# A change to a kernel

A Trainium2 kernel in Tile. Each change is traced through the code before it is run; then its result is given, and at the end why.

## The inputs

From the reference program:

~~~python
D_MODEL = 1024
BATCH = 1
SEQ = 512
DEPTH = 1
N_META = 16
SSM_WIDTH = D_MODEL // 2
SSM_GROUP = 16
SSM_GROUPS = SSM_WIDTH // SSM_GROUP
SSM_STATE = 64
MLSTM_WIDTH = D_MODEL // 2
MLSTM_HEADS = 4
MLSTM_HEAD_DIM = MLSTM_WIDTH // MLSTM_HEADS
MLSTM_CHUNK = 64
QK_CONV = 4
FFN_DIM = 2816
FFN_CONV = 3
NORM_EPS = 1e-6
PAD_LOG_INPUT_GATE = -1e4
IN_WIDTHS = (SSM_WIDTH, MLSTM_WIDTH, MLSTM_WIDTH, MLSTM_WIDTH, MLSTM_WIDTH, MLSTM_HEADS, MLSTM_HEADS, D_MODEL, D_MODEL)
IN_SPLITS = tuple(int(s) for s in np.cumsum(IN_WIDTHS)[:-1])
N_IN = int(sum(IN_WIDTHS))
HEAD_DIM = 64
N_HEADS = D_MODEL // HEAD_DIM
N_MOBA = N_HEADS // 4
N_FOX = (N_HEADS - N_MOBA) // 2
N_DIL = N_HEADS - N_MOBA - N_FOX
N_ALIBI = N_MOBA + N_DIL
MOBA_BLOCK = 256
MOBA_TOPK = 3
MOBA_QCHUNK = 32
FOX_QBLOCK = 128
DIL_PAIRS = ((128, 1), (512, 4), (2048, 16))
DIL_BLOCK = 128
D_FF = 4 * D_MODEL
QKV_COLS = 3 * D_MODEL
FOX_GATE_COLS = N_FOX * HEAD_DIM
W_MOBA = N_MOBA * HEAD_DIM
EPS = 1e-6
def setup_inputs(seed=0):
    out = dict(first_inputs(seed))
    for name, value in second_inputs(seed + 1).items():
        if name != "x":
            out[name + "_2"] = value
    return out
def setup_inputs(seed=0):
    import zlib
    import numpy as np
    out = dict(_drawn_inputs(seed))
    spreads = {}
    factors = {'g_mix_post': 3.292,
     'ssm_lambda_re': 8.0,
     'b_qk_conv': 4.444,
     'g_head_norm': 3.896,
     'g_ffn_pre': 3.214,
     'g_ffn_post': 4.757,
     'b_ffn_conv': 4.746,
     'attn_norm_2': 5.109,
     'b_forget_2': 3.489,
     'q_gain_2': 8.0,
     'k_gain_2': 8.0,
     'out_gain_2': 6.346,
     'mlp_norm_2': 4.356}
    for name, (base, spread) in spreads.items():
        noise = np.random.default_rng([zlib.crc32(name.encode()), seed]).standard_normal(out[name].shape)
        drawn = base * np.exp(spread * noise) if base else spread * noise
        out[name] = __import__('jax').numpy.asarray(drawn.astype(out[name].dtype))
    for name, factor in factors.items():
        out[name] = (out[name] * factor).astype(out[name].dtype)
    return out
~~~

## The kernel

This version passes the check below. Parts that the changes do not touch are left out, as marked.

~~~python
import math
from contextlib import ExitStack
import numpy as np
import concourse.bass as bass
import concourse.tile as tile
from concourse import mybir
from concourse._compat import with_exitstack
F = mybir.dt.float32
R = mybir.dt.float32r
I32 = mybir.dt.int32
AF = mybir.ActivationFunctionType
OP = mybir.AluOpType
PSUM = bass.MemoryType.PSUM
D = 1024
L = 528
S = 512
HF = 258
EPS = 1e-6
NEG = -1e30
G, NP, GH, NCH = 32, 64, 16, 66
VEC = {}
_n = 0
# ... lines 23 to 30 left out
NVEC = _n
# ... lines 32 to 37 left out
    def cols(a):
        a = a.reshape(-1)
        return a.reshape(-1, 128).T
    vec = np.zeros((128, NVEC), f4)
    def put(name, a):
        b, e = VEC[name]
        vec[: a.shape[0], b : b + a.shape[1]] = a
# ... lines 45 to 67 left out
    def tiles(w):
        k, m = w.shape
        return w.reshape(k // 128, 128, m // 128, 128).transpose(2, 1, 0, 3).reshape(m // 128, 128, k)
# ... lines 71 to 88 left out
    def tok(w):
        return w.reshape(8, 128, 256).transpose(1, 0, 2).reshape(128, 2048)
# ... lines 91 to 100 left out
    mult = ((off <= 128).astype(int) + (off % 4 == 0) + (off % 16 == 0)) * (off >= 0)
# ... lines 102 to 107 left out
OUT_SHAPE = (8, 128, S)
class Core:
    def __init__(self, tc, ctx, I, O, dbg=False):
# ... lines 111 to 114 left out
        self.cp = ctx.enter_context(tc.tile_pool(name="const", bufs=1))
        self.wp = ctx.enter_context(tc.tile_pool(name="weights", bufs=2))
        self.xp = ctx.enter_context(tc.tile_pool(name="xn", bufs=1))
        self.sp = ctx.enter_context(tc.tile_pool(name="small", bufs=2))
        self.ones = self.cp.tile([128, 1], F, name="ones")
        nc.vector.memset(self.ones, 1.0)
        self.vec = self.cp.tile([128, NVEC], F, name="vec")
        nc.scalar.dma_start(self.vec, I["vec"])
        warm = self.cp.tile([128, 1], F, name="warm")
        nc.scalar.activation(warm, self.ones, AF.Square)
        self.idn = self.cp.tile([128, 128], F, name="idn")
# ... lines 126 to 128 left out
        self.m4 = self.cp.tile([128, 128], F, name="m4")
        self.mB = self.cp.tile([16, 128], F, name="mB")
# ... lines 131 to 134 left out
        self.xh = self.xp.tile([128, 8, L], R, name="xh")
        self.xl = self.xp.tile([128, 8, L], R, name="xl")
    def dump(self, name, hi, lo=None):
        if not self.dbg or "dbg_" + name not in self.O:
            return
        o = self.O["dbg_" + name]
        self.nc.sync.dma_start(o[0], hi.bitcast(F) if lo is not None else hi)
        if lo is not None:
            self.nc.sync.dma_start(o[1], lo.bitcast(F))
    def v(self, name, c=0, n=1, p=128):
        b = VEC[name][0]
        return self.vec[:p, b + c : b + c + n]
    def split_w(self, src, n, eng=None):
        nc = self.nc
        self.wi += 1
        wp = self.wpx if self.wpx is not None and self.wi % 2 else self.wp
        raw = self.wp.tile([128, 1024], F, name="wr", tag="wr", bufs=3)
        nc.sync.dma_start(raw[:, :n], src)
        hi = wp.tile([128, 1024], R, name="wh", tag="wh", bufs=2)
        nc.scalar.copy(hi[:, :n], raw[:, :n])
        lo = wp.tile([128, 1024], R, name="wl", tag="wl", bufs=2)
        (eng or nc.vector).tensor_sub(lo[:, :n], raw[:, :n], hi[:, :n].bitcast(F))
        return hi.rearrange("p (k m) -> p k m", m=128), lo.rearrange("p (k m) -> p k m", m=128)
    def mm3(self, outs, w, kt, xh, xl, first=True, last=True):
        hi, lo = w
        for k in range(kt):
            for t, (a, x) in enumerate(((hi, xh), (hi, xl), (lo, xh))):
                for p, o in enumerate(outs):
                    self.nc.tensor.matmul(o, a[:, k, :], x(k, p), start=first and k == 0 and t == 0,
                                          stop=last and k == kt - 1 and t == 2)
    def rsqrt(self, v, n, out=None):
        nc, sp = self.nc, self.sp
        i = sp.tile([128, n], I32, name="rs_i", tag=f"rs_i{n}")
        nc.vector.tensor_scalar(i, v.bitcast(I32), 1, None, op0=OP.logical_shift_right)
        nc.vector.tensor_scalar(i, i, -1, 0x5F3759DF, op0=OP.mult, op1=OP.add)
        h = sp.tile([128, n], F, name="rs_h", tag=f"rs_h{n}")
        nc.vector.tensor_scalar_mul(h, v, -0.5)
        y = i.bitcast(F)
        a = sp.tile([128, n], F, name="rs_a", tag=f"rs_a{n}")
        for it in range(3):
# ... lines 175 to 177 left out
            y2 = out if last and out is not None else sp.tile([128, n], F, name="rs_y", tag=f"rs_y{n}")
            nc.vector.scalar_tensor_tensor(y2, a, 1.5, y, op0=OP.add, op1=OP.mult)
            y = y2
        return y
    def tok_rstd(self, ps, acc, starts, scale=1.0 / D):
        nc, n = self.nc, len(starts)
        for i, a in enumerate(acc):
            self.tok_sum(ps, a, starts, i == 0, i == len(acc) - 1)
        return self.tok_finish(ps, n, scale)
    def tok_sum(self, ps, a, starts, first, last):
        for j, s in enumerate(starts):
            self.nc.tensor.matmul(ps[:, j : j + 1], a[:, s : s + 128], self.ones, start=first and j == 0,
                                  stop=last, skip_group_check=True)
    def tok_finish(self, ps, n, scale=1.0 / D):
        nc = self.nc
        v = self.sp.tile([128, n], F, name="ms", tag=f"ms{n}")
        nc.vector.tensor_scalar(v, ps[:, :n], scale, EPS, op0=OP.mult, op1=OP.add)
        return self.rsqrt(v, n)
    def bcast_cols(self, cols, placed):
        for j, o in placed:
            self.nc.tensor.transpose(o, cols[:, j : j + 1].to_broadcast([128, 128]), self.idn)
    def exp_small(self, x, n):
        nc, sp = self.nc, self.sp
        def t(nm, d=F):
            return sp.tile([128, n], d, name=nm, tag=f"{nm}{n}", bufs=1)
# ... lines 203 to 217 left out
        nc.vector.scalar_tensor_tensor(o, p, 1.0, e.bitcast(F), op0=OP.add, op1=OP.mult)
        return o
HEADTOK = (14, 270)
def mixer(c):
    nc, tc, I = c.nc, c.tc, c.I
    V, A, P = nc.vector, nc.scalar, nc.gpsimd
    xh, xl = c.xh, c.xl
    with ExitStack() as ctx:
        mp = ctx.enter_context(tc.tile_pool(name="mix", bufs=1))
        pd, pm = c.pd, c.pm
        def dense_ps():
            return pd.tile([128, 2, 512], F, name="d", tag="d")
        def misc():
            return pm.tile([128, 512], F, name="m", tag="m")
        hp = ctx.enter_context(tc.tile_pool(name="heads", bufs=1))
        dr = ctx.enter_context(tc.tile_pool(name="restack", bufs=2, space=bass.MemoryType.DRAM))
        fctx = ctx.enter_context(ExitStack())
        fs = fctx.enter_context(tc.tile_pool(name="front", bufs=1))
        ssm = Ssm(c, hp, fs, misc, dr)
        with tc.tile_pool(name="xin", bufs=7, side="right") as xi:
            xts = []
            for k in range(8):
                xt = xi.tile([128, L], F, name="xt")
# ... lines 241 to 246 left out
            for k in range(8):
                sq = xi.tile([128, L], F, name="sq", tag="sq" if k % 4 else f"acc{k}", bufs=2 if k % 4 else 1)
# ... lines 249 to 254 left out
        rstd = mp.tile([128, L], F, name="rstd")
        rst2 = mp.tile([128, 2, HF], F, name="rst2")
# ... lines 257 to 263 left out
        rstd2v = rstd.rearrange("p (a b) -> p a b", a=2)
        def proj_full(idx, eng=None):
            w = c.split_w(I["w1"][idx], 1024, eng)
            ps = dense_ps()
            c.mm3([ps[:, 0, :264], ps[:, 1, :264]], w, 8,
                  lambda k, p: xh[:, k, 264 * p : 264 * p + 264], lambda k, p: xl[:, k, 264 * p : 264 * p + 264])
            return ps
        def proj_part(src, n=1024, a=None, b=None):
            w = c.split_w(src, n)
            ps = dense_ps()
            if a is None:
                fa = lambda k, p: xh[:, k, HEADTOK[p] : HEADTOK[p] + HF]
                fb = lambda k, p: xl[:, k, HEADTOK[p] : HEADTOK[p] + HF]
            else:
                fa, fb = (lambda k, p: a[:, k, p]), (lambda k, p: b[:, k, p])
            c.mm3([ps[:, 0, :HF], ps[:, 1, :HF]], w, n // 128, fa, fb)
            return ps
        fs2 = fctx.enter_context(tc.tile_pool(name="front2", bufs=1))
# ... lines 282 to 286 left out
        for m in range(4):
            ps = proj_full(m, P)
            u = fs2.tile([128, 8, NCH], F, name="u", tag="sa", bufs=2)
# ... lines 290 to 309 left out
        bp = bctx.enter_context(tc.tile_pool(name="yb", bufs=1))
        ybh = bp.tile([128, 4, 2, HF], R, name="ybh")
        ybl = bp.tile([128, 4, 2, HF], R, name="ybl")
        cctx = ctx.enter_context(ExitStack())
        ml.cp = cctx.enter_context(tc.tile_pool(name="core", bufs=1))
        ml.consts()
        yctx = ctx.enter_context(ExitStack())
        yp = yctx.enter_context(tc.tile_pool(name="ya", bufs=1, side="right"))
        ya = hp.tile([128, 2, 4, 2, HF], R, name="ya", tag="A17")
        yah, yal = ya[:, 0], ya[:, 1]
        mgh = hp.tile([128, 8, 2, HF], R, name="mgh", tag="B18")
        mgl = [None] * 8
        def glu():
# ... lines 323 to 329 left out
            for m in range(4):
                ps = proj_part(I["wglu"][m], 512, yah, yal)
                sg = yp.tile([128, 2, HF], F, name="sg", tag="sg", bufs=2)
# ... lines 333 to 342 left out
        def merge(m):
            sig = []
            for j in range(2):
                ps = proj_part(I["w1"][20 + 2 * m + j])
                sg = hp.tile([128, 2, HF], F, name=f"sg{j}", tag="sig", bufs=6)
# ... lines 348 to 356 left out
            mgl[m] = hp.tile([128, 2, HF], R, name="mgl", tag="qkv", bufs=8)
# ... lines 358 to 377 left out
        c.x1 = y = c.ctx.enter_context(tc.tile_pool(name="resid", bufs=1, side="right")).tile(
            [128, 8, 2, HF], F, name="x1")
        c.wpx = c.fctx.enter_context(tc.tile_pool(name="fweights", bufs=2, side="right"))
        op = ctx.enter_context(tc.tile_pool(name="merge", bufs=2))
        post = PostNorm(c, op, 2 * HF)
# ... lines 383 to 391 left out
        for m in range(8):
            xr = op.tile([128, 2, HF], F, name="xr", tag="xr", bufs=4)
            for p in range(2):
                nc.sync.dma_start(xr[:, p], I["hT"][m][:, HEADTOK[p] : HEADTOK[p] + HF])
            t = op.tile([128, 2, HF], F, name="pt", tag="pt", bufs=2)
# ... lines 397 to 402 left out
        rr = c.xp.tile([128, 2, HF], F, name="ffn_rstd", tag="rrow")
# ... lines 404 to 410 left out
    return rr
def weave(gens, side=None, extra=()):
    n = len(gens) - len(extra)
    live, once = list(gens[:n]), list(gens[n:])
    while live or once:
        for g in list(live):
            if next(g, live) is live:
                live.remove(g)
        if side is not None:
            next(side, None)
        if once:
            next(once.pop(0))
class SumSq:
    def __init__(self, c, pool, n, count):
        self.c, self.pool, self.n, self.count, self.k = c, pool, n, count, 0
        self.parts = []
    def add(self, y, a=1):
        c = self.c
        if self.k == 0:
            sq = self.pool.tile([128, self.n], F, name="nacc", tag="nacc", bufs=1)
        else:
            sq = self.pool.tile([128, self.n], F, name="nsq", tag="nsq", bufs=2)
        c.nc.scalar.activation(sq if a == 1 else sq.rearrange("p (a b) -> p a b", a=a), y, AF.Square)
        if self.k in (0, self.count - 1):
            self.parts.append(sq)
        else:
            c.nc.gpsimd.tensor_add(self.parts[0], self.parts[0], sq)
        self.k += 1
class PostNorm(SumSq):
    def __init__(self, c, pool, n, count=8):
        super().__init__(c, pool, n, count)
    def finish(self, ps, outs, scale=1.0 / D):
        c = self.c
        n = self.n
        starts = (0, 128, 256, 384) if n == 512 else (0, 128, 256, 384, 388)
        cols = c.tok_rstd(ps, self.parts, starts, scale)
        if n == 512:
            c.bcast_cols(cols, [(j, outs[0][:, 128 * j : 128 * j + 128]) for j in range(4)])
        else:
            c.bcast_cols(cols, [(0, outs[0][:, 0:128]), (1, outs[0][:, 128:256]), (2, outs[0][:, 256:384])])
            c.bcast_cols(cols, [(j, outs[1][:, s - 256 : s - 128]) for j, s in ((2, 256), (3, 384), (4, 388))])
        return cols
class PreNorm(SumSq):
    def __init__(self, c, pool, n, g):
        super().__init__(c, pool, n, 8)
        self.g = g
    def split(self, k, x):
        c, n = self.c, self.n
        nc = c.nc
        h, l = (t[:, k, :n].rearrange("p (a b) -> p a b", a=2) for t in (c.xh, c.xl))
        nc.scalar.activation(h, x, AF.Copy, scale=c.v(self.g, k))
        nc.vector.scalar_tensor_tensor(l, x, c.v(self.g, k), h.bitcast(F), op0=OP.mult, op1=OP.subtract)
        self.add(x, 2)
    def finish(self, ps, starts):
        return self.c.tok_rstd(ps, self.parts, starts)
class Ssm:
    def __init__(self, c, pool, front, misc, dram):
        self.c, self.ss, self.misc, self.dr = c, front, misc, dram
        self.hp = pool
        ss = front
        self.rb = ss.tile([128, 2, G, GH], F, name="ssm_b", tag="t4", bufs=2)
        self.rc = ss.tile([128, 2, G, GH], F, name="ssm_c")
        self.CA = pool.tile([128, G, 9, GH], F, name="CA", tag="B18")
        self.X = pool.tile([128, NCH, 2, G], F, name="X", tag="A17")
        self.Yi = pool.tile([128, G, NCH], F, name="Yi")
        self.AR = pool.tile([128, 2, G], F, name="AR")
        self.AI = pool.tile([128, 2, G], F, name="AI")
        self.U, self.ws = {}, {}
    def pads(self):
        ss, dram = self.ss, self.dr
        z = ss.tile([GH, 896], F, name="z", tag="t4", bufs=2)
        self.c.nc.vector.memset(z, 0.0)
        self.kd = []
        for i in range(2):
            kd = dram.tile([GH, 1920], F, name="kd", tag=f"kd{i}", bufs=1)
            self.c.nc.scalar.dma_start(kd[:, :896], z)
            self.kd.append(kd)
    def load(self):
        nc, I = self.c.nc, self.c.I
        nc.sync.dma_start(self.rb.rearrange("p a g h -> p a (g h)"), I["ssm"][:, 0:2])
        nc.sync.dma_start(self.rc.rearrange("p a g h -> p a (g h)"), I["ssm"][:, 2:4])
    def t32(self, nm, n=G, dt=F):
        return self.ss.tile([128, n], dt, name=nm, tag=f"sm{n}", bufs=13)
    def coeffs(self):
        c, nc, ss = self.c, self.c.nc, self.ss
        V, A = nc.vector, nc.scalar
# ... lines 497 to 520 left out
        pr = ss.tile([128, 9, G], F, name="pr")
        pi = ss.tile([128, 9, G], F, name="pi")
# ... lines 523 to 526 left out
        for lo, n in ((1, 1), (2, 2), (4, 4)):
# ... lines 528 to 531 left out
            m1 = ss.tile([128, 4, G], F, name="m1", tag="cm", bufs=2)
# ... lines 533 to 535 left out
            m2 = ss.tile([128, 4, G], F, name="m2", tag="cm", bufs=2)
# ... lines 537 to 556 left out
        self.BB1 = ss.tile([128, G, GH], F, name="BB1")
        self.BB2 = ss.tile([128, G, GH], F, name="BB2")
        m3 = ss.tile([128, G, GH], F, name="m3", tag="m34")
        def bc(x):
            return x.unsqueeze(2).to_broadcast([128, G, GH])
# ... lines 562 to 564 left out
        m4 = ss.tile([128, G, GH], F, name="m4", tag="m34")
# ... lines 566 to 570 left out
        self.pis = ss.tile([128, 9, G], F, name="pis")
# ... lines 572 to 576 left out
    def powers(self):
        V = self.c.nc.vector
        t = self.fs2.tile([128, 2, 9, G], F, name="cpow", tag="ws", bufs=2)
        self.prs, self.pin = t[:, 0], t[:, 1]
        for o, x, a in ((self.prs, self.pr, self.c.v("sgn")), (self.pin, self.pi, -1.0)):
            V.tensor_scalar_mul(o.rearrange("p e g -> p (e g)"), x.rearrange("p e g -> p (e g)"), a)
    def table(self, eng, out, tmp, x1, x2, p1, p2, gs, e0, ne):
        n = 8
        shp = [128, n, ne, GH]
        def xb(x):
            return x[:, gs : gs + n].unsqueeze(2).to_broadcast(shp)
        def pb(p):
            return p[:, e0 : e0 + ne, gs : gs + n].rearrange("p e g -> p g e").unsqueeze(3).to_broadcast(shp)
        eng.tensor_tensor(tmp, xb(x2), pb(p2), op=OP.mult)
        eng.tensor_tensor(out, xb(x1), pb(p1), op=OP.mult)
        eng.tensor_tensor(out, out, tmp, op=OP.add)
    def prep(self, m, u, eng):
        c, nc, ss, misc = self.c, self.c.nc, self.ss, self.misc
        V, A, P = nc.vector, nc.scalar, nc.gpsimd
        gs = 8 * m
        U = self.U[m] = self.hp.tile([128, 8, NCH], F, name="U", tag="qkv", bufs=8)
        ud = self.dr.tile([8, 128, NCH], F, name="ud", tag="ud")
        nc.scalar.dma_start(ud.rearrange("r p c -> p r c"), u)
        nc.scalar.dma_start(U.rearrange("p g c -> p (g c)"), ud.rearrange("r (h g) c -> (r h) (g c)", g=8))
        wt = (ss.tile([128, 8, 8, GH], F, name="wt", tag="t4", bufs=2) if eng is V else
              self.fs2.tile([128, 8, 8, GH], F, name="wt", tag="tm", bufs=1))
        tmp = (ss if eng is V else self.fs2).tile([128, 8, 8, GH], F, name="tmp", tag="tt" if eng is V else "kt", bufs=1)
        self.table(eng, wt, tmp, self.BB1, self.BB2, self.pr, self.pis, gs, 0, 8)
        ws = self.fs2.tile([128, 8, 128], F, name="ws", tag="ws", bufs=2)
# ... lines 606 to 612 left out
    def inputs(self, m):
        c, nc, misc = self.c, self.c.nc, self.misc
        A = nc.scalar
# ... lines 616 to 622 left out
            def view(b, e):
                return ps[b:e, : 4 * NCH].rearrange("p (g c) -> p g c", c=NCH)
            def xv(b, e, s):
                return self.X[b:e, :, s, g0 : g0 + 4].rearrange("p c g -> p g c")
# ... lines 627 to 629 left out
    def ctable(self, m):
        tmp = self.ss.tile([128, 8, 9, GH], F, name="tmp", tag="t4", bufs=2)
        self.table(self.c.nc.vector, self.CA[:, 8 * m : 8 * m + 8], tmp, self.rc[:, 0], self.rc[:, 1], self.prs, self.pin,
                   8 * m, 0, 9)
    def kernel(self, m):
        c, nc, ss, misc = self.c, self.c.nc, self.ss, self.misc
        V, A, P = nc.vector, nc.scalar, nc.gpsimd
        gs = 8 * m
        U = self.U[m]
        ca = self.CA[:, gs : gs + 8]
        self.ctable(m)
        kt = self.fs2.tile([GH, 128, 8], F, name="kt", tag="kt", bufs=1)
# ... lines 642 to 648 left out
        dm = self.fs2.tile([GH, GH, 8], F, name="dm")
# ... lines 650 to 654 left out
        tm = self.fs2.tile([128, 128, 8], F, name="tm", tag="tm", bufs=1)
# ... lines 656 to 663 left out
    def recur(self):
        P, X = self.c.nc.gpsimd, self.X
        for k in range(1, NCH - 1):
            a = self.hp.tile([128, 2, G], F, name="ra", tag="ra", bufs=2)
            b = self.hp.tile([128, 2, G], F, name="rb", tag="rb", bufs=2)
            P.tensor_tensor(a, self.AR, X[:, k - 1], op=OP.mult)
            P.tensor_tensor(b, self.AI, X[:, k - 1, ::-1], op=OP.mult)
            P.tensor_tensor(a, a, X[:, k], op=OP.add)
            P.tensor_tensor(X[:, k], a, b, op=OP.add)
    def back(self, yp):
        c, nc, misc = self.c, self.c.nc, self.misc
        V, A = nc.vector, nc.scalar
        yas = yp.tile([128, 4, L], F, name="yas")
        for m in range(4):
            gs = 8 * m
            ys = yp.tile([128, 8, NCH], F, name="ys", tag="ys")
# ... lines 680 to 688 left out
            yt = yp.tile([128, 8, NCH], F, name="yt", tag="yt")
            yd = self.dr.tile([8, 128, NCH], F, name="yd", tag="ud")
# ... lines 691 to 696 left out
class Mlstm:
    TS = (0, 128, 256, 384, 400)
    SS = (0, 128, 256, 384, 512)
    PO = (0, 528, 928, 1200, 1344)
    def __init__(self, c, pool, misc, rstd, proj_full, proj_part, rst2):
        self.c, self.hd, self.misc, self.rstd, self.rst2 = c, pool, misc, rstd, rst2
        self.proj_full, self.proj_part = proj_full, proj_part
        self.ready = {}
    def gates(self, pg):
        c, nc, hd, misc = self.c, self.c.nc, self.hd, self.misc
        V, A, P = nc.vector, nc.scalar, nc.gpsimd
        raw = hd.tile([128, 8, 8], F, name="wgr")
        nc.scalar.dma_start(raw.rearrange("p k m -> p (k m)"), c.I["wg"])
        hi = c.wp.tile([128, 8, 128], R, name="wgh", tag="wh", bufs=2)
# ... lines 711 to 720 left out
        self.f = f = hd.tile([4, L], F, name="f", tag="h2", bufs=3)
        self.li = li = hd.tile([4, L], F, name="li", tag="qkv", bufs=8)
# ... lines 723 to 726 left out
    def rows(self, fs2):
        c, nc, hd, misc = self.c, self.c.nc, self.hd, self.misc
        V, A, P = nc.vector, nc.scalar, nc.gpsimd
        def row(nm):
            return hd.tile([4, L], F, name=nm, tag="h2", bufs=3)
        f, li = (fs2.tile([4, L], F, name=nm, tag="sa", bufs=2) for nm in ("f2", "li2"))
# ... lines 733 to 737 left out
        B = hd.tile([4, L], F, name="B", tag="qkv", bufs=8)
        V.tensor_tensor_scan(B, lf, lf, 0.0, op0=OP.add, op1=OP.bypass)
        V.tensor_sub(li, li, B)
        cm = hd.tile([4, L], F, name="cm")
        V.tensor_tensor_scan(cm, li, li, 0.0, op0=OP.max, op1=OP.max)
# ... lines 743 to 752 left out
        self.Ac = hd.tile([128, 5, 4], F, name="Ac")
# ... lines 754 to 756 left out
        self.em = hd.tile([128, 5, 4], F, name="em")
        A.activation(self.em.rearrange("p i h -> p (i h)"), ps[:, 32:52], AF.Exp, scale=-1.0)
    def consts(self):
        c, nc, cp = self.c, self.c.nc, self.cp
        self.Vt = cp.tile([128, 5, 132], F, name="Vt")
        nc.vector.memset(self.Vt[:, :, 128:129], 1.0)
        self.m4, self.mB = c.m4, c.mB
    def conv(self, ps, ch, out):
        c, nc, hd = self.c, self.c.nc, self.hd
        V, A, P = nc.vector, nc.scalar, nc.gpsimd
        cv = hd.tile([128, 3 + L], F, name="cv", tag="h2", bufs=3)
        V.memset(cv[:, :3], 0.0)
        V.tensor_mul(cv[:, 3:].rearrange("p (a b) -> p a b", a=2), ps[:, :, :264],
                     self.rstd.rearrange("p (a b) -> p a b", a=2))
        y = hd.tile([128, L], F, name="cy", tag="h2", bufs=3)
        A.activation(y, cv[:, 3:], AF.Identity, scale=c.v("w_qk", 4 * ch + 3), bias=c.v("b_qk", ch))
        for i in (2, 1, 0):
            V.scalar_tensor_tensor(y, cv[:, i : i + L], c.v("w_qk", 4 * ch + i), y, op0=OP.mult, op1=OP.add)
        A.activation(out, y, AF.Silu)
    def proj(self, h):
        c, nc, hd = self.c, self.c.nc, self.hd
        V, A = nc.vector, nc.scalar
        q = hd.tile([128, L], F, name="q", tag="qkv", bufs=8)
        self.conv(self.proj_full(4 + 4 * h), h, q)
        yield
        k = hd.tile([128, L], F, name="k", tag="qkv", bufs=8)
# ... lines 783 to 785 left out
        v = hd.tile([128, L], F, name="v", tag="qkv", bufs=8)
# ... lines 787 to 790 left out
        sg = hd.tile([128, 2, HF], F, name="so", tag="sig", bufs=6)
# ... lines 792 to 794 left out
    def core(self, h, ybh, ybl):
        c, nc, hd, cp, misc = self.c, self.c.nc, self.hd, self.cp, self.misc
        V, A = nc.vector, nc.scalar
# ... lines 798 to 805 left out
        nb = cp.tile([128, L], F, name="nb", tag="nb", bufs=1)
        nm = cp.tile([128, 640], F, name="nm", tag="nm", bufs=1)
# ... lines 808 to 817 left out
        Pt = cp.tile([128, 1472], F, name="Pt", tag="Pt", bufs=1)
        sc = 128.0 ** -0.5
        for i in range(5):
            s, t0 = self.SS[i], (128 * i if i < 4 else 400)
            n, w = min(128, L - s), L - t0
            d = cp.tile([128, L], F, name="dw", tag="dw", bufs=2)
# ... lines 824 to 843 left out
        msn = hd.tile([128, 5], F, name="msn", tag="c5", bufs=8)
        den = hd.tile([128, 5], F, name="den", tag="c5", bufs=8)
        hb = cp.tile([128, 5, 128], F, name="hb", tag="hb", bufs=1)
# ... lines 847 to 851 left out
        r = hd.tile([128, 5], F, name="rr", tag="c5", bufs=8)
# ... lines 853 to 855 left out
        w2 = hd.tile([128, 5], F, name="w2", tag="c5", bufs=8)
# ... lines 857 to 873 left out
def c_log_sigmoid(c, row, f, n):
    V, A = c.nc.vector, c.nc.scalar
    e, w = row("ls_e"), row("ls_w")
    V.scalar_tensor_tensor(e, f, -1.0, f, op0=OP.mult, op1=OP.min)
    A.activation(e, e, AF.Exp)
    V.tensor_scalar_add(w, e, 1.0)
    V.scalar_tensor_tensor(e, w, -1.0, e, op0=OP.add, op1=OP.subtract)
    A.activation(w, w, AF.Ln)
    V.tensor_sub(w, w, e)
    V.scalar_tensor_tensor(e, f, 0.0, w, op0=OP.min, op1=OP.subtract)
    return e
def res(c, m):
    return c.x1[:, m, :, 2:HF]
def res_update(c, pool, m, y, g, rs, pre):
    V = c.nc.vector
    t = pool.tile([128, S], F, name="ru", tag="ru", bufs=2)
    if g is None:
        V.tensor_add(res(c, m), res(c, m), y.rearrange("p (a b) -> p a b", a=2))
    else:
        V.scalar_tensor_tensor(t, y, c.v(g, m), rs, op0=OP.mult, op1=OP.mult)
        c.nc.gpsimd.tensor_add(res(c, m), res(c, m), t.rearrange("p (a b) -> p a b", a=2))
    if pre is not None:
        pre.split(m, res(c, m))
def ffn(c, rr):
    nc, tc, I = c.nc, c.tc, c.I
    V, A, P = nc.vector, nc.scalar, nc.gpsimd
    xh, xl = c.xh, c.xl
    with ExitStack() as ctx:
        fp = ctx.enter_context(tc.tile_pool(name="ffn", bufs=2))
        pd, pm = c.pd, c.pm
        ah = fp.tile([128, 11, S], R, name="ah", bufs=1)
        al = fp.tile([128, 11, S], R, name="al", bufs=1)
        y = fp.tile([128, 8, S], F, name="fy", bufs=1)
        post = PostNorm(c, fp, S)
        def half(x):
            return lambda k, p: x[:, k, HF * p : HF * p + HF]
        def inner(x):
            return lambda k, p: x[:, k, : 2 * HF].rearrange("p (a b) -> p a b", a=2)[:, :, 2:]
        for ch in range(2):
            for j in range(11):
                f = 11 * ch + j
                w = c.split_w(I["wgu"][f, 0], 1024)
                ps = pd.tile([128, 2, 512], F, name="fg", tag="d")
                c.mm3([ps[:, 0, :HF], ps[:, 1, :HF]], w, 8, half(xh), half(xl))
                gs = fp.tile([128, 2, HF], F, name="gs")
                V.tensor_mul(gs, ps[:, :, :HF], rr)
                a = fp.tile([128, 2, 256], F, name="ga")
# ... lines 921 to 926 left out
                ps = pm.tile([128, 512], F, name="fm", tag="m")
                c.mm3([ps.rearrange("p (a b) -> p a b", a=2)], w, 8, inner(xh), inner(xl))
                t = fp.tile([128, 2, 256], F, name="gt")
# ... lines 930 to 934 left out
            for m in range(8):
                ps = pm.tile([128, 512], F, name="fm", tag="m")
# ... lines 937 to 945 left out
        rs = pm.tile([128, 512], F, name="fm", tag="m")
        post.finish(pm.tile([128, 512], F, name="fm", tag="m"), [rs])
# ... lines 948 to 950 left out
        cols = pre.finish(pm.tile([128, 512], F, name="fm", tag="m"), (0, 128, 256, 384))
        keep_rstd(c, cols, pm.tile([128, 512], F, name="fm", tag="m"))
        c.dump("x1", c.x1[:, :, :, 2:])
def keep_rstd(c, cols, ps):
    V, A = c.nc.vector, c.nc.scalar
    c.rcol = c.cp.tile([128, 4], F, name="rcol")
    c.rcol2 = c.cp.tile([128, 4], F, name="rcol2")
    V.tensor_copy(c.rcol, cols)
    V.tensor_mul(c.rcol2, cols, cols)
    c.rrow = c.xp.tile([128, S], F, name="rrow", tag="rrow")
    c.bcast_cols(cols, [(j, ps[:, 128 * j : 128 * j + 128]) for j in range(4)])
    A.copy(c.rrow, ps)
def attn(c):
    nc, tc, I = c.nc, c.tc, c.I
    V, A, P = nc.vector, nc.scalar, nc.gpsimd
    xh, xl = c.xh, c.xl
    with ExitStack() as ctx:
        ap = ctx.enter_context(tc.tile_pool(name="attn", bufs=2))
        pd = ctx.enter_context(tc.tile_pool(name="apd", bufs=3, space=PSUM))
        po_ = ctx.enter_context(tc.tile_pool(name="apo", bufs=1, space=PSUM))
        pm = ctx.enter_context(tc.tile_pool(name="apm", bufs=2, space=PSUM))
        def dense():
            return pd.tile([128, 512], F, name="ad", tag="ad")
        def scores():
            return pm.tile([128, 512], F, name="as", tag="as", bufs=2)
        def turned():
            return pm.tile([128, 512], F, name="at", tag="at", bufs=2)
        oT = ap.tile([128, 8, S], F, name="oT", bufs=1)
        yh = ap.tile([128, 5, S], R, name="yh", bufs=1)
        yl = ap.tile([128, 5, S], R, name="yl", bufs=1)
        identb = ap.tile([128, 128], mybir.dt.bfloat16, name="identb", bufs=1)
        V.tensor_copy(identb, c.idn)
        maskb = ap.tile([128, 128], mybir.dt.bfloat16, name="maskb", bufs=1)
        P.memset(maskb, 0.0)
        P.affine_select(maskb, maskb, pattern=[[-1, 128]], compare_op=OP.is_ge, fill=NEG, base=0,
                        channel_multiplier=1)
        qg8 = ap.tile([128, 8], F, name="qg8", bufs=1)
        V.tensor_scalar_mul(qg8, c.v("q_gain", 0, 8), 0.125)
        dr = ctx.enter_context(tc.tile_pool(name="cumrow", bufs=1, space=bass.MemoryType.DRAM))
        def tokproj(src, pss):
            for kk in range(2):
                hi, lo = (x.rearrange("p k m -> p (k m)").rearrange("p (k m) -> p k m", m=256)
                          for x in c.split_w(src[:, 1024 * kk : 1024 * kk + 1024], 1024))
                for k4 in range(4):
                    k = 4 * kk + k4
                    for tt in range(4):
                        o = pss[tt // 2][:, 256 * (tt % 2) : 256 * (tt % 2) + 256]
                        for i, (x, w) in enumerate(((xh, hi), (xl, hi), (xh, lo))):
                            nc.tensor.matmul(o, x[:, k, 128 * tt : 128 * tt + 128], w[:, k4],
                                             start=k == 0 and i == 0 and tt % 2 == 0,
                                             stop=k == 7 and i == 2, skip_group_check=True)
                    if k < 7:
                        yield
        vs, qn = {}, {}
        def values(ch):
            pss = [dense(), dense()]
            yield from tokproj(I["wqkv"][ch, 2], pss)
            vh = ap.tile([128, 4, 256], R, name="vh", tag="vh", bufs=2)
            vl = ap.tile([128, 4, 256], R, name="vl", tag="vl", bufs=2)
            for tt in range(4):
                p = pss[tt // 2][:, 256 * (tt % 2) : 256 * (tt % 2) + 256]
                A.activation(vh[:, tt], p, AF.Copy, scale=c.rcol[:, tt : tt + 1])
                V.scalar_tensor_tensor(vl[:, tt], p, c.rcol[:, tt : tt + 1], vh[:, tt].bitcast(F),
                                       op0=OP.mult, op1=OP.subtract)
            vs[ch] = vh, vl
            yield
        def qk(ch, s):
            pss = [dense(), dense()]
            yield from tokproj(I["wqkv"][ch, s], pss)
            ms = c.sp.tile([128, 16], F, name="qms", tag="qms")
            o = ap.tile([128, 4, 256], F, name="qn", tag="qn", bufs=3)
            for b in range(2):
                A.copy(o[:, 2 * b : 2 * b + 2].rearrange("p a b -> p (a b)"), pss[b])
                sq = ap.tile([128, 8, 64], F, name="sq", tag="sq", bufs=1)
                ov = o[:, 2 * b : 2 * b + 2].rearrange("p t (h d) -> p (t h) d", d=64)
                P.tensor_mul(sq, ov, ov)
                V.tensor_reduce(ms[:, 8 * b : 8 * b + 8], sq, axis=mybir.AxisListType.X, op=OP.add)
            w = c.sp.tile([128, 16], F, name="qw", tag="qw")
            V.tensor_mul(w.rearrange("p (t h) -> p t h", h=4), ms.rearrange("p (t h) -> p t h", h=4),
                         c.rcol2.unsqueeze(2).to_broadcast([128, 4, 4]))
            V.tensor_scalar(w, w, 1.0 / 64, EPS, op0=OP.mult, op1=OP.add)
            r = c.rsqrt(w, 16)
            V.tensor_mul(ms.rearrange("p (t h) -> p t h", h=4), r.rearrange("p (t h) -> p t h", h=4),
                         c.rcol.unsqueeze(2).to_broadcast([128, 4, 4]))
            for b in range(2):
                ov = o[:, 2 * b : 2 * b + 2].rearrange("p t (h d) -> p (t h) d", d=64)
                V.tensor_mul(ov, ov, ms[:, 8 * b : 8 * b + 8].unsqueeze(2).to_broadcast([128, 8, 64]))
            qn[ch, s] = o
            yield
        st = {}
        def stacks(pair):
            ch, pr = divmod(pair, 2)
            pq, pk = turned(), turned()
            for s, dst in ((0, pq), (1, pk)):
                for tt in range(4):
                    nc.tensor.transpose(dst[:, 128 * tt : 128 * tt + 128],
                                        qn[ch, s][:, tt, 128 * pr : 128 * pr + 128], c.idn)
            for e in range(2):
                me, ot = (slice(0, 64), slice(64, 128)) if e == 0 else (slice(64, 128), slice(0, 64))
                qs = ap.tile([128, S], R, name="qs", tag="qs", bufs=3)
                kh = ap.tile([128, S], R, name="kh", tag="kh", bufs=3)
                kl = ap.tile([128, S], R, name="kl", tag="kl", bufs=3)
                b = VEC["k_gain"][0] + pair
                g = c.vec[me, b : b + 1]
                A.activation(kh[me], pk[me], AF.Copy, scale=g)
                V.scalar_tensor_tensor(kl[me], pk[me], g, kh[me].bitcast(F), op0=OP.mult, op1=OP.subtract)
                nc.scalar.dma_start(kh[ot].bitcast(F), kh[me].bitcast(F))
                nc.scalar.dma_start(kl[ot].bitcast(F), kl[me].bitcast(F))
                g = qg8[me, pair : pair + 1]
                A.activation(qs[me], pq[me], AF.Copy, scale=g)
                V.scalar_tensor_tensor(qs[ot], pq[me], g, qs[me].bitcast(F), op0=OP.mult, op1=OP.subtract)
                st[2 * pair + e] = qs, kh, kl
        off = (0, 128, 384, 768)
        prob = {}
        def softmax(h):
            qs, kh, kl = st.pop(h)
            fox = 4 <= h < 10
            tab = ap.tile([128, S], F, name="tab", tag="tab", bufs=3)
            if fox:
                nc.sync.dma_start(tab, ncum[h - 4 : h - 3].to_broadcast([128, S]))
            else:
                nc.sync.dma_start(tab, I["tab"][h if h < 4 else h - 6])
            p = ap.tile([128, 1280], F, name="p", tag="p", bufs=2)
            mx = c.sp.tile([128, 4], F, name="mx", tag="mx")
            den = c.sp.tile([128, 4], F, name="den", tag="dn")
            for i in range(4):
                n = 128 * (i + 1)
                ps = scores()
                q = qs[:, 128 * i : n]
                nc.tensor.matmul(ps[:, :n], q, kh[:, :n], start=True, stop=False)
                if fox:
                    nc.tensor.matmul(ps[:, 128 * i : n], identb, maskb, start=False, stop=False,
                                     skip_group_check=True)
                nc.tensor.matmul(ps[:, :n], q, kl[:, :n], start=False, stop=True)
                t = tab[:, :n] if fox else tab[:, 384 - 128 * i :]
                V.tensor_tensor_reduce(out=p[:, off[i] : off[i] + n], in0=ps[:, :n], in1=t, scale=1.0, scalar=-3e38,
                                       op0=OP.add, op1=OP.max, accum_out=mx[:, i : i + 1])
                yield
            V.tensor_scalar_mul(mx, mx, -1.0)
            for i in range(4):
                pi = p[:, off[i] : off[i] + 128 * (i + 1)]
                A.activation(pi, pi, AF.Exp, bias=mx[:, i : i + 1], accum_out=den[:, i : i + 1])
            V.reciprocal(den, den)
            for i in range(4):
                pi = p[:, off[i] : off[i] + 128 * (i + 1)]
                P.tensor_scalar(pi, pi, den[:, i : i + 1], 1.0, op0=OP.mult, op1=OP.mult)
            prob[h] = p
            yield
        def mix(h):
            p = prob.pop(h)
            po = po_.tile([128, 512], F, name="ao", tag="ao")
            pair, e = divmod(h, 2)
            vh, vl = vs[h // 4]
            s = slice(128 * (pair % 2), 128 * (pair % 2) + 128)
            for j in range(4):
                pt = turned()
                n = 512 - 128 * j
                for i in range(j, 4):
                    nc.tensor.transpose(pt[:, 128 * (i - j) : 128 * (i - j) + 128],
                                        p[:, off[i] + 128 * j : off[i] + 128 * j + 128], c.idn)
                ph = ap.tile([128, S], R, name="ph", tag="ph" if j else "ph0", bufs=2 if j else 1)
                pl = ap.tile([128, S], R, name="pl", tag="pl", bufs=2)
                A.copy(ph[:, :n], pt[:, :n])
                V.tensor_sub(pl[:, :n], pt[:, :n], ph[:, :n].bitcast(F))
                yield
                o = po[:, 128 * j :]
                a, b = vh[:, j, s], vl[:, j, s]
                nc.tensor.matmul(o, a, ph[:, :n], start=j == 0, stop=False, skip_group_check=True)
                nc.tensor.matmul(o, a, pl[:, :n], start=False, stop=False, skip_group_check=True)
                if j:
                    nc.tensor.matmul(o, b, ph[:, :n], start=False, stop=False, skip_group_check=True)
                else:
                    last = (o, b, ph)
            nc.tensor.matmul(*last, start=False, stop=True, skip_group_check=True)
            r = slice(64 * e, 64 * e + 64)
            A.copy(oT[r, pair], po[r])
            yield
        def normed(b, n, oh, ol):
            post = PostNorm(c, ap, S, n)
            for j in range(n):
                post.add(oT[:, b + j])
            rs = turned()
            post.finish(turned(), [rs], 1.0 / (128 * n))
            for j in range(n):
                m = b + j
                V.scalar_tensor_tensor(oT[:, m], oT[:, m], c.v("out_gain", m), rs, op0=OP.mult, op1=OP.mult)
                if b == 2:
                    P.tensor_mul(oT[:, m], oT[:, m], sig[j])
                A.copy(oh[:, m, :S], oT[:, m])
                V.tensor_sub(ol[:, m, :S], oT[:, m], oh[:, m, :S].bitcast(F))
        sig = {}
        def slices(ps, w, kt, a, b, step):
            hi, lo = w
            for k in range(kt):
                for t, (x, y) in enumerate(((hi, a), (hi, b), (lo, a))):
                    nc.tensor.matmul(ps, x[:, k], y[:, k, :S], start=k == 0 and t == 0, stop=k == kt - 1 and t == 2)
                if k % step == step - 1 and k < kt - 1:
                    yield
        def gate(m):
            ps = dense()
            yield from slices(ps, c.split_w(I["wgf"][m], 1024), 8, xh, xl, 2)
            sg = ap.tile([128, S], F, name="sgf", tag="sgf", bufs=3)
            V.tensor_mul(sg, ps, c.rrow)
            A.activation(sg, sg, AF.Sigmoid)
            sig[m] = sg
            yield
        def out_part(m):
            ps = dense()
            yield from slices(ps, c.split_w(I["wo2"][m][:, :640], 640), 5, yh, yl, 2)
            V.tensor_add(res(c, m), res(c, m), ps.rearrange("p (a b) -> p a b", a=2))
            yield
        def forget():
            raw = ap.tile([128, 8, 6], F, name="wfr", bufs=1)
            nc.scalar.dma_start(raw.rearrange("p k m -> p (k m)"), I["wf"])
            hi = c.wp.tile([128, 8, 128], R, name="wfh", tag="wh", bufs=2)
# ... lines 1166 to 1172 left out
            def row(nm):
                return ap.tile([6, S], F, name=nm, tag="sgf", bufs=3)
# ... lines 1175 to 1183 left out
            d = dr.tile([6, S], F, name="ncum")
# ... lines 1185 to 1190 left out
        def fillers():
            for ch in range(1, 4):
                yield from qk(ch, 0)
                yield from qk(ch, 1)
                yield from values(ch)
            for m in range(3):
                yield from gate(m)
            for m in range(8):
                yield from out_part(m)
        fill = fillers()
        def run(g):
            if g is not None:
                next(g, None)
        stacks(0)
        for h in range(17):
            sm = softmax(h) if h < 16 else None
            mx = mix(h - 1) if h else None
            for step in range(6):
                if step < 5:
                    run(sm)
                run(mx)
                if h < 16:
                    run(fill)
            if h % 2 and h < 15:
                stacks((h + 1) // 2)
            if h == 5:
                normed(0, 2, yh, yl)
            if h == 13:
                normed(2, 3, yh, yl)
        normed(5, 3, xh, xl)
        for _ in fill:
            pass
        pre = PreNorm(c, ap, S, "mlp_norm")
        for m in range(8):
            w = c.split_w(I["wo2"][m][:, 640:], 384)
# ... lines 1226 to 1235 left out
def mlp(c):
    nc, tc, I = c.nc, c.tc, c.I
    V, A, P = nc.vector, nc.scalar, nc.gpsimd
    xh, xl = c.xh, c.xl
    with ExitStack() as ctx:
        fp = ctx.enter_context(tc.tile_pool(name="mlp", bufs=3))
        c.wpx = ctx.enter_context(tc.tile_pool(name="mweights", bufs=2))
        pds = [ctx.enter_context(tc.tile_pool(name=f"mpd{i}", bufs=4, space=PSUM)) for i in range(2)]
        count = iter(range(1000))
        def dense():
            i = next(count)
            return pds[i % 2 if i > 3 else 0].tile([128, 512], F, name="mp", tag="mp")
        ah = fp.tile([128, 16, S], R, name="mah", bufs=1)
        al = fp.tile([128, 16, S], R, name="mal", bufs=1)
        for ch in range(2):
            for j in range(16):
# ... lines 1252 to 1254 left out
                t = fp.tile([128, S], F, name="mt")
# ... lines 1256 to 1259 left out
            for m in range(8):
# ... lines 1261 to 1268 left out
                else:
                    t = fp.tile([128, 2, 256], F, name="mo")
# ... lines 1271 to 1273 left out
def build(ctx, tc, I, O, dbg=False, stages=3):
    c = Core(tc, ctx, I, O, dbg)
    with ExitStack() as c.fctx:
        c.pd = c.fctx.enter_context(tc.tile_pool(name="pd", bufs=2, space=PSUM))
        c.pm = c.fctx.enter_context(tc.tile_pool(name="pm", bufs=4, space=PSUM))
# ... lines 1279 to 1287 left out
def kernel(**inputs):
    import concourse.bacc as bacc
    from concourse.bass_utils import run_bass_kernel_spmd
    arrays = layout(inputs)
    nc = bacc.Bacc("TRN2", target_bir_lowering=False, num_devices=1)
    I = {k: nc.dram_tensor(f"in_{k}_dram", v.shape, F, kind="ExternalInput").ap() for k, v in arrays.items()}
    O = {"out": nc.dram_tensor("out_0_dram", OUT_SHAPE, F, kind="ExternalOutput").ap()}
    with tile.TileContext(nc, schedule_with_timeline_sim=True) as tc:
        build(tc, I, O)
    r = run_bass_kernel_spmd(nc, [{f"in_{k}_dram": v for k, v in arrays.items()}], core_ids=[0])
    got = r.results[0]["out_0_dram"]
    return np.ascontiguousarray(got.reshape(D, S).T)[None]
~~~

## The check

Each version is built for the chip and then run in the instruction-level simulator with its race detector on. The run must end, and the outputs must be finite and agree with the reference within bounds. A version can fail by a data race, a semaphore race, a deadlock, NaN or inf, wrong values, a read of memory that it has not written, or a refusal by the build. The simulator fills memory that was never written with NaN and refuses most reads of bytes that still belong to an earlier tile. Tile gives a tile its slot at its first write; tiles of one tag take their slots in the order in which the code first writes them, while other ready work may be reordered; a deadlock over slots is found when the kernel is built.

## Change 1, to the kernel above

~~~diff
--- before.py
+++ after.py
@@ -975,7 +975,7 @@
             return pm.tile([128, 512], F, name="as", tag="as", bufs=2)
         def turned():
             return pm.tile([128, 512], F, name="at", tag="at", bufs=2)
-        oT = ap.tile([128, 8, S], F, name="oT", bufs=1)
+        oT = {}
         yh = ap.tile([128, 5, S], R, name="yh", bufs=1)
         yl = ap.tile([128, 5, S], R, name="yl", bufs=1)
         identb = ap.tile([128, 128], mybir.dt.bfloat16, name="identb", bufs=1)
@@ -1005,14 +1005,13 @@
         def values(ch):
             pss = [dense(), dense()]
             yield from tokproj(I["wqkv"][ch, 2], pss)
-            vh = ap.tile([128, 4, 256], R, name="vh", tag="vh", bufs=2)
-            vl = ap.tile([128, 4, 256], R, name="vl", tag="vl", bufs=2)
+            vv = ap.tile([128, 4, 4, 2, 64], R, name="vv", tag="vv", bufs=2)
             for tt in range(4):
-                p = pss[tt // 2][:, 256 * (tt % 2) : 256 * (tt % 2) + 256]
-                A.activation(vh[:, tt], p, AF.Copy, scale=c.rcol[:, tt : tt + 1])
-                V.scalar_tensor_tensor(vl[:, tt], p, c.rcol[:, tt : tt + 1], vh[:, tt].bitcast(F),
+                p = pss[tt // 2][:, 256 * (tt % 2) : 256 * (tt % 2) + 256].rearrange("p (h d) -> p h d", d=64)
+                A.activation(vv[:, tt, :, 0], p, AF.Copy, scale=c.rcol[:, tt : tt + 1])
+                V.scalar_tensor_tensor(vv[:, tt, :, 1], p, c.rcol[:, tt : tt + 1], vv[:, tt, :, 0].bitcast(F),
                                        op0=OP.mult, op1=OP.subtract)
-            vs[ch] = vh, vl
+            vs[ch] = vv
             yield
         def qk(ch, s):
             pss = [dense(), dense()]
@@ -1070,7 +1069,7 @@
                 nc.sync.dma_start(tab, ncum[h - 4 : h - 3].to_broadcast([128, S]))
             else:
                 nc.sync.dma_start(tab, I["tab"][h if h < 4 else h - 6])
-            p = ap.tile([128, 1280], F, name="p", tag="p", bufs=2)
+            p = ap.tile([128, 1280], F, name="p", tag="p", bufs=3)
             mx = c.sp.tile([128, 4], F, name="mx", tag="mx")
             den = c.sp.tile([128, 4], F, name="den", tag="dn")
             for i in range(4):
@@ -1100,44 +1099,46 @@
             p = prob.pop(h)
             po = po_.tile([128, 512], F, name="ao", tag="ao")
             pair, e = divmod(h, 2)
-            vh, vl = vs[h // 4]
-            s = slice(128 * (pair % 2), 128 * (pair % 2) + 128)
+            vv = vs[h // 4]
             for j in range(4):
                 pt = turned()
                 n = 512 - 128 * j
                 for i in range(j, 4):
                     nc.tensor.transpose(pt[:, 128 * (i - j) : 128 * (i - j) + 128],
                                         p[:, off[i] + 128 * j : off[i] + 128 * j + 128], c.idn)
-                ph = ap.tile([128, S], R, name="ph", tag="ph" if j else "ph0", bufs=2 if j else 1)
-                pl = ap.tile([128, S], R, name="pl", tag="pl", bufs=2)
+                ph = ap.tile([128, S], R, name="ph", tag="ph", bufs=2)
+                pl = ap.tile([128, S], R, name="pl", tag="pl" if j else "pl0", bufs=2 if j else 1)
                 A.copy(ph[:, :n], pt[:, :n])
                 V.tensor_sub(pl[:, :n], pt[:, :n], ph[:, :n].bitcast(F))
                 yield
-                o = po[:, 128 * j :]
-                a, b = vh[:, j, s], vl[:, j, s]
+                o, a = po[:, 128 * j :], vv[:, j, h % 4].rearrange("p a d -> p (a d)")
                 nc.tensor.matmul(o, a, ph[:, :n], start=j == 0, stop=False, skip_group_check=True)
-                nc.tensor.matmul(o, a, pl[:, :n], start=False, stop=False, skip_group_check=True)
                 if j:
-                    nc.tensor.matmul(o, b, ph[:, :n], start=False, stop=False, skip_group_check=True)
+                    nc.tensor.matmul(o, a, pl[:, :n], start=False, stop=False, skip_group_check=True)
                 else:
-                    last = (o, b, ph)
+                    last = (o, a, pl)
             nc.tensor.matmul(*last, start=False, stop=True, skip_group_check=True)
-            r = slice(64 * e, 64 * e + 64)
-            A.copy(oT[r, pair], po[r])
+            r, f = (slice(64 * x, 64 * x + 64) for x in (e, 1 - e))
+            t = ap.tile([128, S], F, name="osum", tag="nsq", bufs=2)
+            A.copy(t[r], po[f])
+            if e == 0:
+                oT[pair] = ap.tile([128, S], F, name="oT", tag="oT", bufs=5)
+            V.tensor_add(oT[pair][r], po[r], t[r])
             yield
         def normed(b, n, oh, ol):
             post = PostNorm(c, ap, S, n)
             for j in range(n):
-                post.add(oT[:, b + j])
+                post.add(oT[b + j])
             rs = turned()
             post.finish(turned(), [rs], 1.0 / (128 * n))
             for j in range(n):
                 m = b + j
-                V.scalar_tensor_tensor(oT[:, m], oT[:, m], c.v("out_gain", m), rs, op0=OP.mult, op1=OP.mult)
+                o = oT.pop(m)
+                V.scalar_tensor_tensor(o, o, c.v("out_gain", m), rs, op0=OP.mult, op1=OP.mult)
                 if b == 2:
-                    P.tensor_mul(oT[:, m], oT[:, m], sig[j])
-                A.copy(oh[:, m, :S], oT[:, m])
-                V.tensor_sub(ol[:, m, :S], oT[:, m], oh[:, m, :S].bitcast(F))
+                    P.tensor_mul(o, o, sig[j])
+                A.copy(oh[:, m, :S], o)
+                V.tensor_sub(ol[:, m, :S], o, oh[:, m, :S].bitcast(F))
         sig = {}
         def slices(ps, w, kt, a, b, step):
             hi, lo = w
@@ -1202,9 +1203,10 @@
             if g is not None:
                 next(g, None)
         stacks(0)
-        for h in range(17):
+        lag = 2
+        for h in range(16 + lag):
             sm = softmax(h) if h < 16 else None
-            mx = mix(h - 1) if h else None
+            mx = mix(h - lag) if h >= lag else None
             for step in range(6):
                 if step < 5:
                     run(sm)
@@ -1213,9 +1215,9 @@
                     run(fill)
             if h % 2 and h < 15:
                 stacks((h + 1) // 2)
-            if h == 5:
+            if h == 4 + lag:
                 normed(0, 2, yh, yl)
-            if h == 13:
+            if h == 12 + lag:
                 normed(2, 3, yh, yl)
         normed(5, 3, xh, xl)
         for _ in fill:
~~~

### Trace

1. The diff, hunk by hunk.
 - `oT` changes from one `[128, 8, S]` tile to a dict.
 - `values` writes one `vv` tile `[128, 4, 4, 2, 64]`, tag `vv`, bufs 2, in place of `vh` and `vl`.
 - Tag `p` goes from 2 to 3 slots.
 - `mix`: the `ph0` slot becomes `pl0`. The stationary operand becomes `vv[:, j, h % 4]`, there are two matmuls per `j`, and `last` holds `pl`. A new tile `t` uses tag `nsq`, `oT[pair]` uses tag `oT` with bufs 5, and a vector add combines them.
 - `normed` takes its tiles from the dict.
 - The main loop gains `lag = 2`: `range(18)`, `mix(h - 2)`, `normed(0, 2)` at h = 6 and `normed(2, 3)` at h = 14.

2. Space per partition. `oT` goes from 16384 to 5 · 2048 = 10240 bytes. `vv` is 2 · 8192, the same as 2 · 4096 twice before. `p` adds 5120. `ph`/`ph0`/`pl` had five 2048-byte slots, and `ph`/`pl`/`pl0` also have five. Tag `nsq` already exists in `ap` with bufs 2 and width 512, through `PostNorm(c, ap, S, n)`. The net is 5120 − 6144 = −1024 bytes, so space is not a problem.

3. Does the packed stationary operand select the right head? Before, head h used columns `128 * (pair % 2)` of the chunk and kept rows 64e to 64e+63, so its columns began at 64(2(pair % 2) + e) = 64(h % 4). Now `vv[:, j, h % 4]` holds 64 hi columns, then 64 lo columns. `p (a d)` merges two contiguous runs into 128 columns. PSUM rows 0–63 receive the hi product and rows 64–127 the lo product. For h = 5: chunk 1, index 1, columns 64–127. The same head is selected.

4. Is the sum complete? For each j, both `ph` and `pl` go through `a`; for j = 0 the `pl` matmul is `last` and covers all 512 columns. `start=j == 0` occurs once per `po`, on the first matmul, with full width. The Trainium skill (PSUM page) says later matmuls without the first flag add where the bit is set, and all 512 columns in all four quadrants are set by that first one. For e = 0, `t[0:64]` takes rows 64–127 and `po[0:64]` is added; for e = 1, `t[64:128]` takes rows 0–63 and `po[64:128]` is added. Both give hi + lo. `V.tensor_add` has one PSUM input and one SBUF input, with equal start partitions, so the two-PSUM-input case does not arise. The 64-partition shift in `A.copy(t[r], po[f])` starts on quadrant boundaries and writes fp32 to SBUF.

5. Slot lifetimes of `p`. `softmax(h)` writes p(h) while `mix(h-2)` reads p(h-2) and p(h-1) waits: three live, three slots. `mix` needs six `next` calls (four in the j loop, one at the end, one to finish), and steps 0–5 supply six. `softmax` reaches `prob[h] = p` at its fifth call, step 4. Both finish within their iteration.

6. Slots of `oT`. Pairs 0 and 1 are popped at h = 6, after `mix(4)` has made pair 2. `normed(2, 3)` follows h = 14, whose `mix(12)` makes pair 6. The live pairs are then 2, 3, 4, 5 and 6: five, with bufs 5. Pair 7 is made by `mix(14)` at h = 16, after 2–4 are released. No cycle forms.

7. Slots of `vv`, which needs the filler count. `tokproj` yields for k = 0..6, which is 7, and `qk` or `values` adds one: 8 calls each, 24 per chunk. Six `run(fill)` calls per h give chunk 1 in h 0–3, chunk 2 in h 4–7 and chunk 3 in h 8–11. `vv(2)` is written at call 48, h = 7 step 5; the last reader of `vv(0)` is `mix(3)` at h = 5. `vv(3)` is written at h = 11; the last reader of `vv(1)` is `mix(7)` at h = 9. This closes without a wait on later code.

8. The gates. `slices` with kt = 8 and step 2 yields at k = 1, 3 and 5, and `gate` yields once more: 4 calls. Three gates are calls 73–84: h = 12 (73–78) and h = 13 (79–84). `sig[2]` exists at the end of h = 13. `normed(2, 3)` after h = 14 reads `sig[0..2]`, all present.

9. What do calls 85–90, in h = 14, trace? `fillers` goes on with `out_part(m)`: `slices(ps, c.split_w(I["wo2"][m][:, :640], 640), 5, yh, yl, 2)`. It reads `y[:, k, :S]` for k = 0..4, yielding at k = 1 and k = 3. Call 85 (step 0) issues k = 0, 1; call 86 issues k = 2, 3; call 87 issues k = 4 and adds into `res(c, 0)`. Calls 88–90 do the same for m = 1.

10. Who has written `yh[:, 2..4]` and `yl[:, 2..4]` by then? The only writers of these tiles in the printed code are `A.copy(oh[:, m, :S], o)` and `V.tensor_sub(ol[:, m, :S], ...)` inside `normed`. `normed(0, 2, yh, yl)` at h = 6 covers m = 0, 1. `normed(2, 3, yh, yl)` covers m = 2, 3, 4 and now stands under `if h == 12 + lag`, that is, after the step loop of h = 14. In the old code it stood after h = 13, immediately before call 85. The new place is six filler calls later, which is too late.

11. Could scheduling mend this? Tile records dependencies in traced order. The read in call 86 precedes the write in trace order, so the write is ordered behind the read and no edge makes the read wait for data. With k = 0 and 1 written, the tiles own their slots, so no slot allocation delays the read either. Matmuls of `out_part(0)` and `out_part(1)` at k = 2, 3 and 4 read bytes of `yh` and `yl` that this tile has never received. They hold either the never-written fill or leftovers of an earlier stage's tile.

12. Could an unseen line advance or stall `fill`? `fill = fillers()` and every `run(fill)` are printed, and so are the bodies of `qk`, `values`, `gate` and `out_part`. The left-out lines of `forget` and those before `fillers` come before the generator is created. The count stands.

13. Remaining places. `normed(5, 3, xh, xl)` runs after `mix(15)` at h = 17, with pairs 5–7 complete. It overwrites `xh`/`xl` at m = 5..7 after the gates and projections have read them. `turned()` use in `normed` still has two tiles for two slots. `pl0` with one slot is released by `last` before the next `mix`.

14. Weighing. The space, packing, accumulation and slot counts close. The fault in steps 9–11 follows from the trace order on every schedule: `out_part(0)` reads `yh[:, 2]` before any write. The forecast is a read of unwritten or stale bytes, refused at that read. NaN reaching `x1` through the same read would be the second form.

Verdict before the run: it reads memory that it has not written, or goes out of bounds (chance of passing: 3 in 100).

### Result

The version read memory that it had not written, or went out of bounds.

~~~text
RuntimeError: Attempt to read data for sbuf tensor yh_8295 (id: 990) accessed memory that's potentially conflicting with
  - ah_5210 (line 904, id: 652)
~~~

## Trying a fix

Steps 9 to 11 found this fault. The message's `yh_8295` (id 990) is the tile read before `normed(2, 3)` writes it; `ah_5210` (line 904, id 652) is the feed-forward stage's earlier tile on those bytes. The line at fault is `if h == 12 + lag:`; filler timing requires 13.

~~~diff
--- before.py
+++ after.py
@@ -1218,5 +1218,5 @@
             if h == 4 + lag:
                 normed(0, 2, yh, yl)
-            if h == 12 + lag:
+            if h == 13:
                 normed(2, 3, yh, yl)
         normed(5, 3, xh, xl)
~~~

After h = 13, `mix(11)` is done, so pairs 2 to 4 are complete, and call 84 has made `sig[2]`. Call 85 then follows the writes of `yh` and `yl` at m = 2 to 4. Pairs 2 to 5 are live there, within five `oT` slots, and pair 6 comes later. The lag and packing remain. The remaining risk is a hidden fault in shared `nsq` slots or in `mix`, which the count does not suggest. Chance of passing: 91 in 100.

The patched version passed the check.

The run confirms that `if h == 13:` removes the refused read and that the rest of the change passes beside it; the patched version was not run on a chip. The patch cures the fault. It gives up one line of the change, the `lag` offset of `normed(2, 3)`, and keeps the packing and the lag of `mix`. Holding back `run(fill)` in h = 14 was another place to mend.

## Why change 1 failed

The rule that decides the case comes from the code and from how Tile orders accesses: a read takes its producer from the writes before it in program order, so the generator's position counts. In the kernel before the change, `if h == 13` put the write straight after call 84, when `sig[2]` had just been made and `out_part(0)` had not begun.

On a chip, not run, the matmuls would take leftover bytes and `V.tensor_add(res(c, m), ...)` would add the products to the residual: wrong values.

The trace in hindsight. The forecast was right, with the right cause. Steps 9 and 10 decided it, and they hold. Recounted, calls 72, 84, 85 and 90, the five live `oT` pairs, the three `p` tiles and the net −1024 bytes all hold. Step 11 left open "never-written fill or leftovers"; the message settles it as leftovers. No verdict rested on left-out lines; step 12 checked that they cannot advance `fill`. The patched version has the same packing, the same lag of `mix` and the same slot counts, and its pass agrees with steps 3 to 5 and 7. With `normed(2, 3)` after h = 13 at most four `oT` pairs are live at once, so that run does not test the five of step 6.

To carry over. When a change delays one stage of a loop that also advances a filler generator, count the generator's calls up to its first read of each slice, and check that the delayed writer still comes earlier in program order.
